# A change to a kernel

A Trainium2 kernel in Tile for eight cores. Each change is traced through the code before it is run; then its result is given, and at the end why.

## The inputs

From the reference program:

~~~python
D_MODEL = 1024
BATCH = 1
SEQ = 2048
DEPTH = 1
CHUNK = 64
D_MIX = D_MODEL
HEAD_DIM = 64
N_HEADS_A = 8
N_HEADS_B = 8
D_A = N_HEADS_A * HEAD_DIM
D_B = N_HEADS_B * HEAD_DIM
SG_BLOCK = 128
Q_BLOCK = 128
D_FF = 2816
CONV_W = 3
EPS = 1e-6
D_IN = 2 * D_A + 3 * D_B + N_HEADS_B
kernel_name = "hymba_gmlp_fox_convffn"
_drawn_inputs = setup_float32
def setup_float32(seed: int = 0) -> dict:
    key = jax.random.key(0)
    ks = jax.random.split(key, 14)
    L = DEPTH
    nrm = jax.random.normal
    return {
        "x": nrm(ks[0], (BATCH, SEQ, D_MODEL), jnp.float32),
        "norm_mix_g": 1.0 + 0.02 * nrm(ks[1], (L, D_MODEL), jnp.float32),
        "w_in": nrm(ks[2], (L, D_MODEL, D_IN), jnp.float32) * D_MODEL ** -0.5,
        "f_bias": 3.0 + 0.5 * nrm(ks[3], (L, N_HEADS_B), jnp.float32),
        "sg_ln_g": 1.0 + 0.02 * nrm(ks[4], (L, N_HEADS_A, HEAD_DIM), jnp.float32),
        "sg_w": nrm(ks[5], (L, N_HEADS_A, SG_BLOCK, SG_BLOCK), jnp.float32) * SG_BLOCK ** -0.5,
        "sg_b": 1.0 + 0.1 * nrm(ks[6], (L, N_HEADS_A, SG_BLOCK), jnp.float32),
        "w_out": nrm(ks[7], (L, D_MIX, D_MODEL), jnp.float32) * D_MIX ** -0.5,
        "norm_ffn_g": 1.0 + 0.02 * nrm(ks[8], (L, D_MODEL), jnp.float32),
        "w_up": nrm(ks[9], (L, D_MODEL, 2 * D_FF), jnp.float32) * D_MODEL ** -0.5,
        "w_conv": nrm(ks[10], (L, CONV_W, 2 * D_FF), jnp.float32) * CONV_W ** -0.5,
        "b_conv": 0.02 * nrm(ks[11], (L, 2 * D_FF), jnp.float32),
        "w_down": nrm(ks[12], (L, D_FF, D_MODEL), jnp.float32) * D_FF ** -0.5,
        "norm_final_g": 1.0 + 0.02 * nrm(ks[13], (D_MODEL,), jnp.float32),
    }
def setup_float32(seed=0):
    import zlib
    import numpy as np
    out = dict(_drawn_inputs(seed))
    spreads = {}
    factors = {'norm_mix_g': 3.347,
     'sg_ln_g': 7.966,
     'norm_ffn_g': 12.255,
     'b_conv': 24.799,
     'norm_final_g': 20.645,
     'sg_b': 2.865}
    for name, (base, spread) in spreads.items():
        noise = np.random.default_rng([zlib.crc32(name.encode()), seed]).standard_normal(out[name].shape)
        drawn = base * np.exp(spread * noise) if base else spread * noise
        out[name] = __import__('jax').numpy.asarray(drawn.astype(out[name].dtype))
    for name, factor in factors.items():
        out[name] = (out[name] * factor).astype(out[name].dtype)
    return out
def setup_inputs():
    return {k: jnp.asarray(v).astype(jnp.bfloat16) for k, v in setup_float32(0).items()}
~~~

## The kernel

This version passes the check below. Lines that stand in the diff are not repeated here, as marked.

~~~python
import numpy as np
import concourse.bass as bass
from concourse import mybir
BF = mybir.dt.bfloat16
F32 = mybir.dt.float32
AF = mybir.ActivationFunctionType
ALU = mybir.AluOpType
AX = mybir.AxisListType
NEG = -1.0e30
EPS = 1e-6
GROUPS = [list(range(8))]
NJ = 22
# ... lines 13 to 30 stand in the diff
    SYNC = mybir.DependencyInfo(mybir.DependencyClass.Sync, mybir.DependencyReason.DATA)
    def gate(dma, on):
        tc.add_manual_dep(dma.ins, on.ins.name, SYNC, reason="pace the weight loads")
    cpool_cm = tc.sbuf_pool(name="const", bufs=1)
    cpool = cpool_cm.__enter__()
    big_cm = tc.sbuf_pool(name="big", bufs=1)
# ... lines 37 to 44 stand in the diff
    w_up += [big.tile([128, 8, 2, 256], BF, name=f"w_up{c}", offset=LATE + 8192 * (c - 8)) for c in range(8, 11)]
    x2 = big.tile([128, 2, 1024], F32, name="x2", offset=X2)
    prm_a = cpool.tile([128, 24], F32, name="prm_a")
    prm_b = cpool.tile([128, 88], F32, name="prm_b")
    prm_c = cpool.tile([128, 88], F32, name="prm_c")
    gfin = cpool.tile([128, 1024], BF, name="gfin")
    eps = cpool.tile([128, 1], F32, name="eps")
    mhalf = cpool.tile([128, 2], F32, name="mhalf")
    h2T = cpool.tile([128, 8, 258], BF, name="h2T")
# ... lines 54 to 104 stand in the diff
        q_snd = big.tile([64, 8, 256], BF, name="q_snd", offset=LATE + 10272)
# ... lines 106 to 146 stand in the diff
                         start=(k == 0), stop=(k == 7))
        V.tensor_tensor(out=fa[:], in0=fps[:, 0:16].rearrange("p (m h) -> p m h", m=2),
                        in1=fb[:].unsqueeze(1).to_broadcast([128, 2, 8]), op=ALU.add)
        S.activation(out=fe[:], in_=fa[:], func=AF.Abs)
        S.activation(out=fe[:], in_=fe[:], func=AF.Exp, scale=-1.0)
        S.activation(out=fe[:], in_=fe[:], func=AF.Ln, bias=1.0)
# ... lines 153 to 165 stand in the diff
        r2 = sp.tile([24, 256], F32, name="r2")
        V.tensor_copy(out=ch[:], in_=cps[0:24, 0:256])
# ... lines 168 to 187 stand in the diff
                        src = ps[64 * e:64 * e + 64, (c - 1) * 256:(c + 1) * 256].rearrange("p (c t) -> p c t", c=2)
                        dst = sv[:, e, c - 1:c + 1, :]
                        if e == 0:
                            S.activation(out=dst, in_=src, func=AF.Copy, scale=0.125 if w == 0 else 1.0)
                        else:
                            V.tensor_scalar(out=dst, in0=src, scalar1=0.125 if w == 0 else 1.0, scalar2=None, op0=ALU.mult)
        with tc.collective(replica_groups=GROUPS, shared_outs=[qT[:], kT[:], vr[:]], sems=2) as cc:
            s_qk, s_v = cc.sems
            n = cc.remote_dma_broadcast_einops(
                kT[67:70, :].rearrange("p (r t) -> p r t", r=8), c_snd[:], remote_sem=s_qk, rearrange="R (S a) t -> S a R t")
            nv = cc.remote_dma_broadcast_einops(
                vr[:].rearrange("p (r m) d -> p r (m d)", r=8), v_snd[:].rearrange("p s m d -> p s (m d)"),
                remote_sem=s_v, rearrange="R p S f -> S p R f")
            n += cc.remote_dma_broadcast_einops(
                qT[0:64, :].rearrange("p (r t) -> p r t", r=8), q_snd[:], remote_sem=s_qk, rearrange="R p S f -> S p R f")
            n += cc.remote_dma_broadcast_einops(
# ... lines 204 to 388 stand in the diff
                    in0=tp[:, 512 * hh:512 * hh + 512].rearrange("p (k t) -> p k t", k=4),
# ... lines 390 to 403 stand in the diff
                              in_=halo_r[:].rearrange("p r f -> p (r f)")[:, bass.ds(pid * 16, 16)].rearrange("p (k t) -> p k t", k=8))
            acc = pp.tile([128, 1024], F32, name="acc", tag="acc", bufs=2)
            acts = []
            def down(j, at):
                for nn in range(2):
                    T.matmul(acc[:, nn * 512:(nn + 1) * 512], lhsT=at[:], rhs=w_dn[j // 2][:, j % 2, nn * 512:(nn + 1) * 512],
                             start=(j == 0), stop=(j == NJ - 1))
            for j in range(NJ):
                ps = pp.tile([128, 512], F32, name="up", tag="up", bufs=4)
                for a in range(2):
                    for k in range(8):
                        T.matmul(ps[:, a * 256:a * 256 + 130], lhsT=w_up[j // 2][:, k, a, (j % 2) * 128:(j % 2) * 128 + 128],
                                 rhs=h2T[:, k, m * 128:m * 128 + 130], start=(k == 0), stop=(k == 7))
                ts = []
                for a in range(2):
                    c = a * NJ + j
                    y = fp.tile([128, 128], F32, name=f"y{a}", tag=f"y{a}", bufs=3)
                    b0 = a * 256
                    S.activation(out=y[:], in_=ps[:, b0 + 2:b0 + 130], func=AF.Identity,
                                 bias=prm_c[:, 44 + c:45 + c], scale=prm_c[:, c:c + 1])
                    V.scalar_tensor_tensor(out=y[:], in0=ps[:, b0 + 1:b0 + 129], scalar=prm_b[:, 44 + c:45 + c], in1=y[:],
                                           op0=ALU.mult, op1=ALU.add)
                    z = fp.tile([128, 128], BF if a else F32, name=f"z{a}", tag=f"z{a}", bufs=3)
                    V.scalar_tensor_tensor(out=z[:], in0=ps[:, b0:b0 + 128], scalar=prm_b[:, c:c + 1], in1=y[:],
                                           op0=ALU.mult, op1=ALU.add)
                    ts.append(z)
                sg = fp.tile([128, 128], BF, name="sg", tag="sg", bufs=3)
                S.activation(out=sg[:], in_=ts[0][:], func=AF.Silu)
                at = fp.tile([128, 128], BF, name="at", tag="at", bufs=4)
                P.tensor_tensor(out=at[:], in0=sg[:], in1=ts[1][:], op=ALU.mult)
                acts.append(at)
                if j >= 2:
                    down(j - 2, acts[j - 2])
            down(NJ - 2, acts[NJ - 2])
            down(NJ - 1, acts[NJ - 1])
            x3 = fp.tile([128, 1024], F32, name="x3", tag="x3", bufs=2)
            jk = fp.tile([128, 1024], BF, name="jk", tag="jk", bufs=1)
            sf = fp.tile([128, 1], F32, name="sf", tag="sf", bufs=2)
            V.tensor_tensor(out=x3[:], in0=acc[:], in1=x2[:, m, :], op=ALU.add)
            S.activation(out=jk[:], in_=x3[:], func=AF.Square, accum_out=sf[:])
            V.tensor_scalar(out=sf[:], in0=sf[:], scalar1=1.0 / 1024, scalar2=EPS, op0=ALU.mult, op1=ALU.add)
            P.tensor_tensor(out=sf[:], in0=sf[:], in1=mhalf[:, 0:1], op=ALU.pow)
            y = fp.tile([128, 1024], BF, name="yo", tag="yo", bufs=2)
            V.scalar_tensor_tensor(out=y[:], in0=x3[:], scalar=sf[:], in1=gfin[:], op0=ALU.mult, op1=ALU.mult)
            with tc.collective(replica_groups=GROUPS, shared_outs=[o_all[m][:]], sems=1) as cc:
                (s_f,) = cc.sems
                n = cc.remote_dma_broadcast_einops(o_all[m][:], y[:], remote_sem=s_f, repeat="R p f -> S p R f")
                cc.wait_inc(s_f, n, acquire=[o_all[m][:]])
            nc.sync.dma_start(out=out[0].rearrange("(r m p) c -> m p r c", m=2, p=128)[m], in_=o_all[m][:])
    big_cm.__exit__(None, None, None)
    cpool_cm.__exit__(None, None, None)
~~~

## The check

Each version is built for the chip and then run in the instruction-level simulator with its race detector on. The run must end, and the outputs must be finite and agree with the reference within bounds. A version can fail by a data race, a semaphore race, a deadlock, NaN or inf, wrong values, a read of memory that it has not written, or a refusal by the build. The simulator fills memory that was never written with NaN and refuses most reads of bytes that still belong to an earlier tile. Tile gives a tile its slot at its first write; tiles of one tag take their slots in the order in which the code first writes them, while other ready work may be reordered; a deadlock over slots is found when the kernel is built. The race detector takes semaphore waits and drains, with what follows from them, as order. Queue order serves between TensorE's matmuls and transposes, except in the row-tile case below; on another engine it does not order a compute instruction's write after an earlier compute instruction's read, whatever the distance. It also counts as data races, when nothing orders them, two engines on one PSUM bank and 32-partition quadrant, reads included; two matmuls from different row tiles of one tiling mode into one bank and quadrant; and two Pool instructions in which different Q7 cores both read or both write the same 16 partitions, the cores being counted from each operand's start partition. A wait on an engine's compute instruction covers its earlier compute instructions. Most reads of SBUF or PSUM bytes last written under another tensor's name are refused, padding included.

## Change 1, to the kernel above

~~~diff
--- before.py
+++ after.py
@@ -13,18 +13,20 @@
 DFF = 2816
 def input_shard_spec():
     return {"x": (None, ("core_a", "core_b", "hbm"), None)}
-def _consts():
-    i = np.arange(128)
-    ident = np.eye(128, dtype=np.float32)
-    mask_ts = np.where(i[None, :] > i[:, None], NEG, 0.0).astype(np.float32)
-    mask_st = np.where(i[:, None] > i[None, :], NEG, 0.0).astype(np.float32)
-    negtri = np.where(i[:, None] <= i[None, :], -1.0, 0.0).astype(np.float32)
-    negone = -np.ones((128, 128), np.float32)
-    sel = np.zeros((128, 4), np.float32)
-    for a in range(3):
-        sel[:, a] = (i % 3 == a)
-    return np.concatenate([ident, mask_ts, mask_st, negtri, negone, sel], axis=1)
 def kernel(tc, ins, outs):
+    ET = mybir.EngineType
+    with tc.manual_schedule(engines={ET.PE, ET.Activation, ET.DVE, ET.SP}):
+        _kernel(tc, ins, outs)
+def _merge(a, b, lead=1):
+    n, res, done = max(len(a) - lead, 1), [], 0
+    for x, f in enumerate(a):
+        res.append(f)
+        if x + 1 >= lead:
+            upto = len(b) * (x + 2 - lead) // (n + 1)
+            res += b[done:upto]
+            done = max(done, upto)
+    return res + b[done:]
+def _kernel(tc, ins, outs):
     nc = tc.nc
     out = outs[0]
     V, S, P, T = nc.vector, nc.scalar, nc.gpsimd, nc.tensor
@@ -37,8 +39,9 @@
     big = big_cm.__enter__()
     WO, LATE, X2 = 45056, 45056 + 16384, 45056 + 16384 + 24576
     xs = cpool.tile([128, 2, 1024], BF, name="xs")
-    cf = cpool.tile([128, 644], F32, name="cf")
-    cb = cpool.tile([128, 384], BF, name="cb")
+    ident = cpool.tile([128, 128], BF, name="ident")
+    mask_ts = cpool.tile([128, 128], BF, name="mask_ts")
+    mask_st = cpool.tile([128, 128], BF, name="mask_st")
     w_out = big.tile([128, 8, 1024], BF, name="w_out", offset=WO)
     o_all = [big.tile([128, 8, 1024], BF, name=f"o_all{m}", offset=WO) for m in range(2)]
     w_up = [cpool.tile([128, 8, 2, 256], BF, name=f"w_up{c}") for c in range(8)]
@@ -54,51 +57,52 @@
     halo_s = cpool.tile([128, 16], BF, name="halo_s")
     halo_r = cpool.tile([128, 9, 16], BF, name="halo_r")
     w_vf = big.tile([128, 8, 520], BF, name="w_vf", offset=0)
-    w_qk = big.tile([128, 8, 1024], BF, name="w_qk", offset=8320)
-    w_ua = big.tile([128, 8, 1024], BF, name="w_ua", offset=8320 + 16384)
-    PT = [
-        big.tile([128, 16, 512], BF, name="PT0", offset=0),
-        big.tile([128, 12, 512], BF, name="PT1", offset=16384),
-    ]
+    w_qk = [big.tile([128, 8, 512], BF, name=f"w_qk{w}", offset=8320 + 8192 * w) for w in range(2)]
+    w_ua = [big.tile([128, 8, 512], BF, name=f"w_ua{w}", offset=8320 + 16384 + 8192 * w) for w in range(2)]
+    PT = [big.tile([128, 4096], BF, name=f"PT{e}", offset=8192 * e) for e in range(2)]
     w_dn = [big.tile([128, 2, 1024], BF, name=f"w_dn{c}", offset=4096 * c) for c in range(11)]
-    nc.sync.dma_start(out=xs[:, 0, :], in_=ins["x"][0, 0:128, :])
-    nc.scalar.dma_start(out=xs[:, 1, :], in_=ins["x"][0, 128:256, :])
-    ctab = nc.inline_tensor(_consts(), name="ctab")
-    nc.scalar.dma_start(out=cf[:], in_=ctab[:, :])
+    for m in range(2):
+        nc.sync.dma_start(out=xs[:, m, :], in_=ins["x"][0, m * 128:(m + 1) * 128, :])
     w_in = ins["w_in"][0].rearrange("(k p) c -> p k c", p=128)
     nc.sync.dma_start(out=w_vf[:], in_=w_in[:, :, 2048:2568])
+    for w in range(2):
+        nc.sync.dma_start(out=w_qk[w][:], in_=w_in[:, :, 1024 + 512 * w:1536 + 512 * w])
+    for w in (1, 0):
+        nc.sync.dma_start(out=w_ua[w][:], in_=w_in[:, :, 512 * w:512 * w + 512])
     with tc.sbuf_pool(name="st1", bufs=1) as sp, tc.psum_pool(name="psA", bufs=1) as pp:
-        def big_ps(name):
-            return pp.tile([128, 1024], F32, name=name, tag="S", bufs=3)
-        def sml_ps(name, dt=F32):
-            n = 512 if dt == F32 else 1024
-            return pp.tile([128, n], dt, name=name, tag="T", bufs=2)
+        def ps_a(name, dt=F32):
+            return pp.tile([128, 1024 if dt == F32 else 2048], dt, name=name, tag="A", bufs=2)
+        def ps_b(name):
+            return pp.tile([128, 512], F32, name=name, tag="B", bufs=2)
+        def ps_t(name, dt=F32):
+            return pp.tile([128, 512 if dt == F32 else 1024], dt, name=name, tag="T", bufs=2)
         prm_in_a = sp.tile([24, 128], BF, name="prm_in_a")
         prm_in_b = sp.tile([88, 128], BF, name="prm_in_b")
         prm_in_c = sp.tile([88, 128], BF, name="prm_in_c")
         fb = sp.tile([128, 8], BF, name="fb")
+        sel = sp.tile([24, 3], F32, name="sel")
+        ones = sp.tile([128, 128], F32, name="ones")
+        negtri = sp.tile([128, 128], F32, name="negtri")
+        negone = sp.tile([128, 128], F32, name="negone")
         lng = big.tile([128, 512], BF, name="lng", offset=LATE + 20544)
         sgw = big.tile([128, 8, 128], BF, name="sgw", offset=LATE + 21568)
         r8 = lambda ap: ap.rearrange("(k p) -> k p", p=128)
-        nc.scalar.dma_start(out=prm_in_a[0:8, :], in_=r8(ins["norm_mix_g"][0]))
-        nc.scalar.dma_start(out=prm_in_a[8:16, :], in_=r8(ins["norm_ffn_g"][0]))
-        nc.scalar.dma_start(out=prm_in_a[16:24, :], in_=ins["sg_b"][0])
-        nc.scalar.dma_start(out=fb[:], in_=ins["f_bias"][0].partition_broadcast(128))
-        for h in range(2):
-            nc.sync.dma_start(out=w_qk[:, 4 * h:4 * h + 4, :], in_=w_in[:, 4 * h:4 * h + 4, 1024:2048])
-        nc.scalar.dma_start(out=sgw[:], in_=ins["sg_w"][0].rearrange("h t s -> t h s"))
-        nc.scalar.dma_start(out=lng[:], in_=ins["sg_ln_g"][0].rearrange("h d -> (h d)").partition_broadcast(128))
-        for h in range(2):
-            nc.sync.dma_start(out=w_ua[:, 4 * h:4 * h + 4, :], in_=w_in[:, 4 * h:4 * h + 4, 0:1024])
-        nc.scalar.dma_start(out=prm_in_b[0:44, :], in_=r8(ins["w_conv"][0, 0]))
-        nc.scalar.dma_start(out=prm_in_b[44:88, :], in_=r8(ins["w_conv"][0, 1]))
-        nc.scalar.dma_start(out=prm_in_c[0:44, :], in_=r8(ins["w_conv"][0, 2]))
-        nc.scalar.dma_start(out=prm_in_c[44:88, :], in_=r8(ins["b_conv"][0]))
-        nc.scalar.dma_start(out=gfin[:], in_=ins["norm_final_g"][:].partition_broadcast(128))
         S.preload_act_table_set("natural_log_exp_and_others")
+        V.memset(ones[:], 1.0)
+        V.memset(negone[:], -1.0)
         V.memset(eps[:], EPS)
         V.memset(mhalf[:], -0.5)
-        V.memset(halo_r[:, 0, :], 0.0)
+        P.affine_select(out=ident[:], in_=ones[:], pattern=[[-1, 128]], compare_op=ALU.is_equal, fill=0.0, base=0,
+                        channel_multiplier=1)
+        P.dma_start(out=prm_in_a[0:8, :], in_=r8(ins["norm_mix_g"][0]))
+        P.dma_start(out=prm_in_a[8:16, :], in_=r8(ins["norm_ffn_g"][0]))
+        P.dma_start(out=prm_in_a[16:24, :], in_=ins["sg_b"][0])
+        P.dma_start(out=fb[:], in_=ins["f_bias"][0].partition_broadcast(128))
+        P.affine_select(out=negtri[:], in_=negone[:], pattern=[[1, 128]], compare_op=ALU.is_ge, fill=0.0, base=0,
+                        channel_multiplier=-1)
+        sel_np = (np.arange(24)[:, None] % 3 == np.arange(3)[None, :]).astype(np.float32)
+        P.dma_start(out=sel[:], in_=nc.inline_tensor(sel_np, name="sel_tab")[:, :])
+        P.dma_start(out=sgw[:], in_=ins["sg_w"][0].rearrange("h t s -> t h s"))
         qT = big.tile([128, 2048], BF, name="qT", offset=LATE)
         kT = big.tile([128, 2048], BF, name="kT", offset=LATE + 4096)
         vr = big.tile([128, 16, 65], BF, name="vr", offset=LATE + 8192)
@@ -106,41 +110,46 @@
         k_snd = big.tile([64, 8, 256], BF, name="k_snd", offset=LATE + 14368)
         c_snd = sp.tile([24, 256], BF, name="c_snd")
         v_snd = big.tile([128, 8, 2, 65], BF, name="v_snd", offset=LATE + 18464)
-        V.memset(qT[64:70, :], 1.0)
-        V.memset(qT[64:67, :], 0.0)
-        V.memset(kT[64:70, :], 1.0)
-        P.memset(v_snd[:], 1.0)
-        ident = cb[:, 0:128]
-        V.tensor_copy(out=cb[:], in_=cf[:, 0:384])
+        P.memset(qT[64:70, :], 1.0)
+        P.memset(qT[64:67, :], 0.0)
+        P.memset(kT[64:70, :], 1.0)
+        P.memset(v_snd[:, :, :, 64:65], 1.0)
+        zeros = sp.tile([128, 128], BF, name="zeros")
+        V.memset(zeros[:], 0.0)
+        V.memset(halo_r[:, 0, :], 0.0)
+        P.affine_select(out=mask_ts[:], in_=zeros[:], pattern=[[-1, 128]], compare_op=ALU.is_ge, fill=NEG, base=0,
+                        channel_multiplier=1)
+        P.affine_select(out=mask_st[:], in_=zeros[:], pattern=[[1, 128]], compare_op=ALU.is_ge, fill=NEG, base=0,
+                        channel_multiplier=-1)
         junk = sp.tile([128, 1024], BF, name="junk")
         ss = sp.tile([128, 2], F32, name="ss")
         rs = sp.tile([128, 2], F32, name="rs")
         xn = sp.tile([128, 2, 1024], BF, name="xn")
         hT = sp.tile([128, 8, 256], BF, name="hT")
+        tpa = ps_t("tpa", BF)
+        T.transpose(tpa[:, 0:24], prm_in_a[:], ident[0:24, 0:24])
         for m in range(2):
             S.activation(out=junk[:], in_=xs[:, m, :], func=AF.Square, accum_out=ss[:, m:m + 1])
             S.activation(out=rs[:, m:m + 1], in_=ss[:, m:m + 1], func=AF.Ln, bias=eps[:], scale=1.0 / 1024)
             S.activation(out=rs[:, m:m + 1], in_=rs[:, m:m + 1], func=AF.Exp, scale=-0.5)
+        for m in range(2):
             V.tensor_scalar(out=xn[:, m, :], in0=xs[:, m, :], scalar1=rs[:, m:m + 1], scalar2=None, op0=ALU.mult)
-        tpa = sml_ps("tpa", BF)
-        T.transpose(tpa[:, 0:24], prm_in_a[:], ident[0:24, 0:24])
-        V.tensor_copy(out=prm_a[:], in_=tpa[:, 0:24])
-        g_mix = prm_a[:, 0:8]
-        for m in range(2):
-            tp = sml_ps("tpx", BF)
+            if m == 0:
+                V.tensor_copy(out=prm_a[:], in_=tpa[:, 0:24])
+            tp = ps_b("tpx")[:].bitcast(BF)
             for k in range(8):
-                T.transpose(tp[:, k * 128:(k + 1) * 128], xn[:, m, k * 128:(k + 1) * 128], ident)
+                T.transpose(tp[:, k * 128:(k + 1) * 128], xn[:, m, k * 128:(k + 1) * 128], ident[:])
             for hh in range(2):
                 V.tensor_tensor(
                     out=hT[:, 4 * hh:4 * hh + 4, m * 128:(m + 1) * 128],
                     in0=tp[:, 512 * hh:512 * hh + 512].rearrange("p (k t) -> p k t", k=4),
-                    in1=g_mix[:, 4 * hh:4 * hh + 4].unsqueeze(2).to_broadcast([128, 4, 128]),
+                    in1=prm_a[:, 4 * hh:4 * hh + 4].unsqueeze(2).to_broadcast([128, 4, 128]),
                     op=ALU.mult,
                 )
         ls = sp.tile([128, 2, 8], F32, name="ls")
         fa = sp.tile([128, 2, 8], F32, name="fa")
         fe = sp.tile([128, 2, 8], F32, name="fe")
-        fps = sml_ps("fps")
+        fps = ps_t("fps")
         for m in range(2):
             for k in range(8):
                 T.matmul(fps[:, m * 8:m * 8 + 8], lhsT=hT[:, k, m * 128:(m + 1) * 128], rhs=w_vf[:, k, 512:520],
@@ -153,13 +162,17 @@
         V.scalar_tensor_tensor(out=ls[:], in0=fa[:], scalar=0.0, in1=fe[:], op0=ALU.min, op1=ALU.subtract)
         ls3 = sp.tile([128, 2, 8, 3], F32, name="ls3")
         V.tensor_copy(out=ls3[:], in_=ls[:].unsqueeze(3).to_broadcast([128, 2, 8, 3]))
-        negtri, negone = cf[:, 384:512], cf[:, 512:640]
-        cps = sml_ps("cps")
+        for m in range(2):
+            ps = ps_b("vps")
+            for k in range(8):
+                T.matmul(ps[:], lhsT=hT[:, k, m * 128:(m + 1) * 128], rhs=w_vf[:, k, 0:512], start=(k == 0), stop=(k == 7))
+            S.copy(out=v_snd[:, :, m, 0:64], in_=ps[:].rearrange("p (h d) -> p h d", h=8))
+        cps = ps_t("cps")
         l0 = ls3[:, 0].rearrange("p h a -> p (h a)")
         l1 = ls3[:, 1].rearrange("p h a -> p (h a)")
-        T.matmul(cps[0:24, 0:128], lhsT=l0, rhs=negtri, start=True, stop=True)
-        T.matmul(cps[0:24, 128:256], lhsT=l0, rhs=negone, start=True, stop=False)
-        T.matmul(cps[0:24, 128:256], lhsT=l1, rhs=negtri, start=False, stop=True)
+        T.matmul(cps[0:24, 0:128], lhsT=l0, rhs=negtri[:], start=True, stop=True)
+        T.matmul(cps[0:24, 128:256], lhsT=l0, rhs=negone[:], start=True, stop=False)
+        T.matmul(cps[0:24, 128:256], lhsT=l1, rhs=negtri[:], start=False, stop=True)
         ch = sp.tile([24, 256], BF, name="ch")
         cm = sp.tile([24, 256], BF, name="cm")
         r1 = sp.tile([24, 256], F32, name="r1")
@@ -168,20 +181,15 @@
         V.tensor_tensor(out=r1[:], in0=cps[0:24, 0:256], in1=ch[:], op=ALU.subtract)
         V.tensor_copy(out=cm[:], in_=r1[:])
         V.tensor_tensor(out=r2[:], in0=r1[:], in1=cm[:], op=ALU.subtract)
-        V.tensor_scalar(out=r1[:], in0=ch[:], scalar1=cf[0:24, 640:641], scalar2=None, op0=ALU.mult)
-        V.scalar_tensor_tensor(out=r1[:], in0=cm[:], scalar=cf[0:24, 641:642], in1=r1[:], op0=ALU.mult, op1=ALU.add)
-        V.scalar_tensor_tensor(out=c_snd[:], in0=r2[:], scalar=cf[0:24, 642:643], in1=r1[:], op0=ALU.mult, op1=ALU.add)
-        for m in range(2):
-            ps = sml_ps("vps")
-            for k in range(8):
-                T.matmul(ps[:], lhsT=hT[:, k, m * 128:(m + 1) * 128], rhs=w_vf[:, k, 0:512], start=(k == 0), stop=(k == 7))
-            S.copy(out=v_snd[:, :, m, 0:64], in_=ps[:].rearrange("p (h d) -> p h d", h=8))
+        V.tensor_scalar(out=r1[:], in0=ch[:], scalar1=sel[:, 0:1], scalar2=None, op0=ALU.mult)
+        V.scalar_tensor_tensor(out=r1[:], in0=cm[:], scalar=sel[:, 1:2], in1=r1[:], op0=ALU.mult, op1=ALU.add)
+        V.scalar_tensor_tensor(out=c_snd[:], in0=r2[:], scalar=sel[:, 2:3], in1=r1[:], op0=ALU.mult, op1=ALU.add)
         for w, snd in ((0, q_snd), (1, k_snd)):
-            ps = big_ps("qkps")
+            ps = ps_a("qkps")
             sv = snd[:].rearrange("p (c e) t -> p e c t", e=2)
             for c in range(4):
                 for k in range(8):
-                    T.matmul(ps[:, c * 256:(c + 1) * 256], lhsT=w_qk[:, k, w * 512 + c * 128:w * 512 + (c + 1) * 128],
+                    T.matmul(ps[:, c * 256:(c + 1) * 256], lhsT=w_qk[w][:, k, c * 128:(c + 1) * 128],
                              rhs=hT[:, k, :], start=(k == 0), stop=(k == 7))
                 if c % 2 == 1:
                     for e in range(2):
@@ -204,185 +212,218 @@
                 kT[0:64, :].rearrange("p (r t) -> p r t", r=8), k_snd[:], remote_sem=s_qk, rearrange="R p S f -> S p R f")
             cc.wait_inc(s_qk, n, acquire=[qT[:], kT[:]])
             cc.wait_inc(s_v, nv, acquire=[vr[:]])
+        P.dma_start(out=lng[:], in_=ins["sg_ln_g"][0].rearrange("h d -> (h d)").partition_broadcast(128))
+        P.dma_start(out=prm_in_b[0:44, :], in_=r8(ins["w_conv"][0, 0]))
+        P.dma_start(out=prm_in_b[44:88, :], in_=r8(ins["w_conv"][0, 1]))
+        P.dma_start(out=prm_in_c[0:44, :], in_=r8(ins["w_conv"][0, 2]))
+        P.dma_start(out=prm_in_c[44:88, :], in_=r8(ins["b_conv"][0]))
+        P.dma_start(out=gfin[:], in_=ins["norm_final_g"][:].partition_broadcast(128))
+        nm3 = sp.tile([128, 16, 128], BF, name="nm3")
+        P.memset(nm3[:], 0.0)
         u = sp.tile([128, 2, 512], BF, name="u")
         va = big.tile([128, 2, 512], F32, name="va", offset=X2)
         cen = big.tile([128, 2, 512], F32, name="cen", offset=X2 + 4096)
         vn = sp.tile([128, 2, 512], BF, name="vn")
         for half, dst in ((1, va), (0, u)):
-            ps = big_ps("uaps")
             for m in range(2):
+                ps = ps_b("uaps")
                 for k in range(8):
-                    T.matmul(ps[:, m * 512:(m + 1) * 512], lhsT=hT[:, k, m * 128:(m + 1) * 128],
-                             rhs=w_ua[:, k, half * 512:(half + 1) * 512], start=(k == 0), stop=(k == 7))
-                S.activation(out=dst[:, m, :], in_=ps[:, m * 512:(m + 1) * 512], func=AF.Gelu)
+                    T.matmul(ps[:], lhsT=hT[:, k, m * 128:(m + 1) * 128], rhs=w_ua[half][:, k, :], start=(k == 0), stop=(k == 7))
+                S.activation(out=dst[:, m, :], in_=ps[:], func=AF.Gelu)
+        S.preload_act_table_set("natural_log_exp_and_others")
         hv = lambda t: t[:].rearrange("p m (h d) -> p (m h) d", d=64)
         mu = sp.tile([128, 16], F32, name="mu")
         var = sp.tile([128, 16], F32, name="var")
+        wT = sp.tile([128, 8, 128], BF, name="wT")
         V.tensor_reduce(out=mu[:], in_=hv(va), axis=AX.X, op=ALU.add)
         V.tensor_scalar(out=mu[:], in0=mu[:], scalar1=1.0 / 64, scalar2=None, op0=ALU.mult)
-        V.tensor_tensor(out=hv(cen), in0=hv(va), in1=mu[:].unsqueeze(2).to_broadcast([128, 16, 64]), op=ALU.subtract)
+        P.tensor_tensor(out=hv(cen), in0=hv(va), in1=mu[:].unsqueeze(2).to_broadcast([128, 16, 64]), op=ALU.subtract)
         P.tensor_tensor(out=va[:], in0=cen[:], in1=cen[:], op=ALU.mult)
-        V.tensor_reduce(out=var[:], in_=hv(va), axis=AX.X, op=ALU.add)
-        S.activation(out=var[:], in_=var[:], func=AF.Ln, bias=eps[:], scale=1.0 / 64)
-        S.activation(out=var[:], in_=var[:], func=AF.Exp, scale=-0.5)
         P.tensor_tensor(out=cen[:], in0=cen[:], in1=lng[:].unsqueeze(1).to_broadcast([128, 2, 512]), op=ALU.mult)
-        V.tensor_tensor(out=hv(vn), in0=hv(cen), in1=var[:].unsqueeze(2).to_broadcast([128, 16, 64]), op=ALU.mult)
-        for src, dst in ((prm_in_b, prm_b), (prm_in_c, prm_c)):
-            tpb = sml_ps("tpb", BF)
-            T.transpose(tpb[:, 0:88], src[:], ident[0:88, 0:88])
-            S.copy(out=dst[:], in_=tpb[:, 0:88])
-        wT = sp.tile([128, 8, 128], BF, name="wT")
-        tpw = sml_ps("tpw", BF)
-        for h in range(8):
-            T.transpose(tpw[:, h * 128:(h + 1) * 128], sgw[:, h, :], ident)
-        S.copy(out=wT[:].rearrange("p h t -> p (h t)"), in_=tpw[:])
-        V.memset(wT[64:128, :, 0:64], 0.0)
-        mx = big_ps("mx")
-        outa = sp.tile([128, 2, 512], BF, name="outa")
-        for h in range(8):
-            T.matmul(mx[:, h * 128:(h + 1) * 128], lhsT=wT[:, h, :], rhs=vn[:, :, 64 * h:64 * h + 64], start=True, stop=True)
-            V.scalar_tensor_tensor(
-                out=outa[:, :, 64 * h:64 * h + 64], in0=mx[:, h * 128:(h + 1) * 128].rearrange("p (m d) -> p m d", m=2),
-                scalar=prm_a[:, 16 + h:17 + h], in1=u[:, :, 64 * h:64 * h + 64], op0=ALU.add, op1=ALU.mult)
-        mixT = sp.tile([128, 8, 256], BF, name="mixT")
-        for m in range(2):
-            tp = sml_ps("tpo", BF)
-            for k in range(4):
-                T.transpose(tp[:, k * 128:(k + 1) * 128], outa[:, m, k * 128:(k + 1) * 128], ident)
-            S.copy(out=mixT[:, 0:4, m * 128:(m + 1) * 128], in_=tp[:, 0:512].rearrange("p (k t) -> p k t", k=4))
+        def sg_var():
+            V.tensor_reduce(out=var[:], in_=hv(va), axis=AX.X, op=ALU.add)
+            S.activation(out=var[:], in_=var[:], func=AF.Ln, bias=eps[:], scale=1.0 / 64)
+            S.activation(out=var[:], in_=var[:], func=AF.Exp, scale=-0.5)
+            P.tensor_tensor(out=hv(vn), in0=hv(cen), in1=var[:].unsqueeze(2).to_broadcast([128, 16, 64]), op=ALU.mult)
+        def sg_wT():
+            tpw = ps_t("tpw", BF)
+            for h in range(8):
+                T.transpose(tpw[:, h * 128:(h + 1) * 128], sgw[:, h, :], ident[:])
+            V.tensor_copy(out=wT[:].rearrange("p h t -> p (h t)"), in_=tpw[:])
+            P.memset(wT[64:128, :, 0:64], 0.0)
+        def conv_prm():
+            tpb = ps_t("tpb", BF)
+            T.transpose(tpb[:, 0:88], prm_in_b[:], ident[0:88, 0:88])
+            T.transpose(tpb[:, 128:216], prm_in_c[:], ident[0:88, 0:88])
+            V.tensor_copy(out=prm_b[:], in_=tpb[:, 0:88])
+            V.tensor_copy(out=prm_c[:], in_=tpb[:, 128:216])
         pre = sp.tile([128, 8], F32, name="pre")
         tot = sp.tile([128, 8], F32, name="tot")
-        ones8 = sp.tile([128, 8], F32, name="ones8")
-        V.memset(ones8[:], 1.0)
-        V.memset(pre[:], 0.0)
+        selr = sp.tile([128, 128], F32, name="selr")
+        negO = sp.tile([128, 8], F32, name="negO")
+        negO16 = sp.tile([128, 8, 2], F32, name="negO16")
+        P.memset(pre[:], 0.0)
+        P.memset(selr[64:70, :], 1.0)
+        P.memset(selr[64:67, :], 0.0)
         V.tensor_copy(out=tot[64:70, :], in_=kT[64:70, :].rearrange("p (r t) -> p r t", r=8)[:, :, 255])
-        V.tensor_tensor_scan(out=pre[64:70, 1:8], data0=ones8[64:70, 0:7], data1=tot[64:70, 0:7], initial=0.0,
+        V.tensor_tensor_scan(out=pre[64:70, 1:8], data0=ones[64:70, 0:7], data1=tot[64:70, 0:7], initial=0.0,
                              op0=ALU.mult, op1=ALU.add)
-        selr = sp.tile([128, 128], F32, name="selr")
-        V.memset(selr[64:70, :], 1.0)
-        V.memset(selr[64:67, :], 0.0)
-        ops = sml_ps("ops")
+        ops = ps_t("ops")
         T.matmul(ops[:, 0:8], lhsT=selr[64:70, :], rhs=pre[64:70, :], start=True, stop=True)
-        negO = sp.tile([128, 8], F32, name="negO")
         V.tensor_copy(out=negO[:], in_=ops[:, 0:8])
-        negO16 = sp.tile([128, 8, 2], F32, name="negO16")
         V.tensor_copy(out=negO16[:], in_=negO[:].unsqueeze(2).to_broadcast([128, 8, 2]))
         nO16 = negO16[:].rearrange("p r m -> p (r m)")
-        nm3 = sp.tile([128, 4, 4, 128], BF, name="nm3")
-        P.memset(nm3[:], 0.0)
         o_snd = sp.tile([128, 16, 64], BF, name="o_snd")
-        mask_ts, mask_st = cb[:, 128:256], cb[:, 256:384]
         reduces = []
-        for G in range(4):
-            nm = sp.tile([128, 4], F32, name="nm", tag="nm", bufs=2)
-            for il in range(4):
-                i = 4 * G + il
-                pm = sp.tile([128, 16], F32, name="pm", tag="pm", bufs=2)
-                ncol = (i + 1) * 128
-                for c0 in range(0, ncol, 1024):
-                    c1 = min(c0 + 1024, ncol)
-                    ps = big_ps("p1")
-                    for d0 in range(c0, c1, 512):
-                        d1 = min(d0 + 512, c1)
-                        diag = d1 == ncol
-                        T.matmul(ps[:, d0 - c0:d1 - c0], lhsT=qT[0:70, i * 128:(i + 1) * 128], rhs=kT[0:70, d0:d1],
-                                 start=True, stop=not diag)
-                        if diag:
-                            T.matmul(ps[:, ncol - 128 - c0:ncol - c0], lhsT=ident, rhs=mask_ts, start=False, stop=True)
-                    nb = (c1 - c0) // 128
-                    r = V.tensor_reduce(out=pm[:, c0 // 128:c1 // 128],
-                                        in_=ps[:, 0:c1 - c0].rearrange("p (b s) -> p b s", b=nb), axis=AX.X, op=ALU.max)
-                    reduces.append((c1 - c0, r))
-                pj = sp.tile([128, 16], F32, name="pj", tag="pj", bufs=2)
-                V.tensor_tensor(out=pj[:, 0:i + 1], in0=pm[:, 0:i + 1], in1=nO16[:, 0:i + 1], op=ALU.add)
-                V.tensor_reduce(out=nm[:, il:il + 1], in_=pj[:, 0:i + 1], axis=AX.X, op=ALU.max, negate=True)
-            e1 = sp.tile([128, 4], F32, name="e1", tag="e1", bufs=2)
-            e2 = sp.tile([128, 4], F32, name="e2", tag="e2", bufs=2)
-            V.tensor_copy(out=nm3[:, G, :, 0], in_=nm[:])
-            V.tensor_tensor(out=e1[:], in0=nm[:], in1=nm3[:, G, :, 0], op=ALU.subtract)
-            V.tensor_copy(out=nm3[:, G, :, 1], in_=e1[:])
-            V.tensor_tensor(out=e2[:], in0=e1[:], in1=nm3[:, G, :, 1], op=ALU.subtract)
-            V.tensor_copy(out=nm3[:, G, :, 2], in_=e2[:])
-            tpm = sml_ps("tpm", BF)
-            for il in range(4):
-                T.transpose(tpm[:, il * 128:(il + 1) * 128], nm3[:, G, il, :], ident)
-            V.tensor_copy(out=qT[64:67, G * 512:(G + 1) * 512], in_=tpm[0:3, 0:512])
-            pt = PT[(G + 1) % 2]
-            for r in range(2 * G + 2):
-                ps = big_ps("p2")
-                for e in range(2):
-                    b = 2 * r + e
-                    t0 = max(b * 128, G * 512)
-                    diag = b >= 4 * G
-                    o0 = e * 512 + t0 - G * 512
-                    T.matmul(ps[:, o0:e * 512 + 512], lhsT=kT[0:70, b * 128:(b + 1) * 128], rhs=qT[0:70, t0:(G + 1) * 512],
+        def pass1(g):
+            pm = sp.tile([128, 2, 16], F32, name="pm", tag="pm", bufs=2)
+            P.memset(pm[:], NEG)
+            items = []
+            for il in range(2):
+                i = 2 * g + il
+                nblk = i + 1
+                cuts = [0, nblk] if nblk <= 8 else [0, (nblk + 1) // 2, nblk]
+                for b0, b1 in zip(cuts[:-1], cuts[1:]):
+                    items.append((il, i, b0, b1))
+            def chunk(il, i, b0, b1, last):
+                ps = ps_a("p1")
+                n = (b1 - b0) * 128
+                for d0 in range(0, n, 512):
+                    d1 = min(d0 + 512, n)
+                    diag = b1 == i + 1 and d1 == n
+                    T.matmul(ps[:, d0:d1], lhsT=qT[0:70, i * 128:(i + 1) * 128], rhs=kT[0:70, b0 * 128 + d0:b0 * 128 + d1],
                              start=True, stop=not diag)
                     if diag:
-                        T.matmul(ps[:, o0:o0 + 128], lhsT=ident, rhs=mask_st, start=False, stop=True)
-                    if diag:
-                        S.activation(out=pt[:, b, t0 - G * 512:512], in_=ps[:, o0:e * 512 + 512], func=AF.Exp,
-                                     bias=negO[:, r:r + 1])
-                if 2 * r < 4 * G:
-                    S.activation(out=pt[:, 2 * r:2 * r + 2, :], in_=ps[:].rearrange("p (b t) -> p b t", b=2), func=AF.Exp,
-                                 bias=negO[:, r:r + 1])
-            ov = sml_ps("ov")
-            for il in range(4):
-                i = 4 * G + il
-                for b in range(i + 1):
-                    T.matmul(ov[:, il * 65:il * 65 + 65], lhsT=pt[:, b, il * 128:(il + 1) * 128], rhs=vr[:, b, :],
-                             start=(b == 0), stop=(b == i))
-            rec = sp.tile([128, 4], F32, name="rec", tag="rec", bufs=2)
-            ov4 = ov[:, 0:260].rearrange("p (i d) -> p i d", i=4)
-            V.reciprocal(out=rec[:], in_=ov4[:, :, 64])
-            V.tensor_tensor(out=o_snd[:, 4 * G:4 * G + 4, :], in0=ov4[:, :, 0:64],
-                            in1=rec[:].unsqueeze(2).to_broadcast([128, 4, 64]), op=ALU.mult)
+                        T.matmul(ps[:, n - 128:n], lhsT=ident[:], rhs=mask_ts[:], start=False, stop=True)
+                r = V.tensor_reduce(out=pm[:, il, b0:b1], in_=ps[:, 0:n].rearrange("p (b s) -> p b s", s=128), axis=AX.X,
+                                    op=ALU.max)
+                reduces.append((n, r))
+                if last:
+                    nk = 2 * g + 2
+                    pj = sp.tile([128, 2, 16], F32, name="pj", tag="pj", bufs=2)
+                    nm = sp.tile([128, 2], F32, name="nm", tag="nm", bufs=2)
+                    V.tensor_tensor(out=pj[:, :, 0:nk], in0=pm[:, :, 0:nk],
+                                    in1=nO16[:, 0:nk].unsqueeze(1).to_broadcast([128, 2, nk]), op=ALU.add)
+                    V.tensor_reduce(out=nm[:], in_=pj[:, :, 0:nk], axis=AX.X, op=ALU.max, negate=True)
+                    V.tensor_copy(out=nm3[:, 2 * g:2 * g + 2, 0], in_=nm[:])
+                    V.tensor_tensor(out=nm3[:, 2 * g:2 * g + 2, 1], in0=nm[:], in1=nm3[:, 2 * g:2 * g + 2, 0], op=ALU.subtract)
+            return [lambda it=it, last=(x == len(items) - 1): chunk(*it, last) for x, it in enumerate(items)]
+        def rowmax(g):
+            tpm = ps_t("tpm", BF)
+            for il in range(2):
+                T.transpose(tpm[:, il * 128:(il + 1) * 128], nm3[:, 2 * g + il, :], ident[:])
+            V.tensor_copy(out=qT[64:66, g * 256:(g + 1) * 256], in_=tpm[0:2, 0:256])
+        def pass2(g):
+            pt = PT[g % 2]
+            def pair(r):
+                ps = ps_b("p2")
+                q0 = g * 256
+                if r < g:
+                    for e in range(2):
+                        b = 2 * r + e
+                        T.matmul(ps[:, e * 256:(e + 1) * 256], lhsT=kT[0:70, b * 128:(b + 1) * 128], rhs=qT[0:70, q0:q0 + 256],
+                                 start=True, stop=True)
+                    n = 512
+                else:
+                    b = 2 * r
+                    T.matmul(ps[:, 0:256], lhsT=kT[0:70, b * 128:(b + 1) * 128], rhs=qT[0:70, q0:q0 + 256], start=True, stop=False)
+                    T.matmul(ps[:, 0:128], lhsT=ident[:], rhs=mask_st[:], start=False, stop=True)
+                    T.matmul(ps[:, 256:384], lhsT=kT[0:70, (b + 1) * 128:(b + 2) * 128], rhs=qT[0:70, q0 + 128:q0 + 256],
+                             start=True, stop=False)
+                    T.matmul(ps[:, 256:384], lhsT=ident[:], rhs=mask_st[:], start=False, stop=True)
+                    n = 384
+                S.activation(out=pt[:, r * 512:r * 512 + n], in_=ps[:, 0:n], func=AF.Exp, bias=negO[:, r:r + 1])
+            return [lambda r=r: pair(r) for r in range(g + 1)]
+        def pv(g):
+            pt = PT[g % 2]
+            st = {}
+            def part(il, b0, b1):
+                if not st:
+                    st["ov"] = ps_t("ov")
+                ov = st["ov"]
+                i = 2 * g + il
+                for b in range(b0, b1):
+                    o0 = b * 256 + (il * 128 if b < 2 * g + 1 else 0)
+                    T.matmul(ov[:, il * 65:il * 65 + 65], lhsT=pt[:, o0:o0 + 128], rhs=vr[:, b, :], start=(b == 0), stop=(b == i))
+                if il == 1 and b1 == i + 1:
+                    rec = sp.tile([128, 2], F32, name="rec", tag="rec", bufs=2)
+                    ov2 = ov[:, 0:130].rearrange("p (i d) -> p i d", i=2)
+                    V.reciprocal(out=rec[:], in_=ov2[:, :, 64])
+                    V.tensor_tensor(out=o_snd[:, 2 * g:2 * g + 2, :], in0=ov2[:, :, 0:64],
+                                    in1=rec[:].unsqueeze(2).to_broadcast([128, 2, 64]), op=ALU.mult)
+            res = []
+            for il in range(2):
+                n = 2 * g + il + 1
+                res += [lambda il=il, b=b, n=n: part(il, b, min(b + 4, n)) for b in range(0, n, 4)]
+            return res
+        outa = sp.tile([128, 2, 512], BF, name="outa")
+        mixT = sp.tile([128, 8, 256], BF, name="mixT")
+        def sg_mix():
+            mx = ps_a("mx")
+            for h in range(8):
+                T.matmul(mx[:, h * 128:(h + 1) * 128], lhsT=wT[:, h, :], rhs=vn[:, :, 64 * h:64 * h + 64], start=True, stop=True)
+            for h in range(8):
+                V.scalar_tensor_tensor(
+                    out=outa[:, :, 64 * h:64 * h + 64], in0=mx[:, h * 128:(h + 1) * 128].rearrange("p (m d) -> p m d", m=2),
+                    scalar=prm_a[:, 16 + h:17 + h], in1=u[:, :, 64 * h:64 * h + 64], op0=ALU.add, op1=ALU.mult)
+        def sg_out():
+            tp = ps_a("tpo", BF)
+            for m in range(2):
+                for k in range(4):
+                    T.transpose(tp[:, m * 512 + k * 128:m * 512 + (k + 1) * 128], outa[:, m, k * 128:(k + 1) * 128], ident[:])
+            for m in range(2):
+                V.tensor_copy(out=mixT[:, 0:4, m * 128:(m + 1) * 128],
+                              in_=tp[:, m * 512:m * 512 + 512].rearrange("p (k t) -> p k t", k=4))
+        first = pass1(7)
+        for f in first + [sg_wT]:
+            f()
+        fill = {6: [conv_prm], 5: [sg_var], 0: [sg_mix, sg_out]}
+        for g in range(7, -1, -1):
+            ahead = (pass1(g - 1) if g else []) + fill.get(g, [])
+            p2, p3 = pass2(g), pv(g + 1) if g < 7 else []
+            rest = [lambda: rowmax(g)] + _merge(p2, p3, 1)
+            for f in _merge(ahead, rest, 1):
+                f()
+        for f in pv(0):
+            f()
         o_rcv = sp.tile([128, 2, 8, 64], BF, name="o_rcv")
         with tc.collective(replica_groups=GROUPS, shared_outs=[o_rcv[:]], sems=1) as cc:
             (s_o,) = cc.sems
             n = cc.remote_dma_broadcast_einops(
                 o_rcv[:], o_snd[:].rearrange("p (s m) d -> p s m d", s=8), remote_sem=s_o, rearrange="R p S m d -> S p m R d")
-            wt = cc.wait_inc(s_o, n, acquire=[o_rcv[:]])
-        up_g = ins["w_up"][0].rearrange("(k p) (a c) -> p k a c", p=128, a=2)
-        dn = ins["w_down"][0].rearrange("(j p) c -> p j c", p=128)
-        wo = ins["w_out"][0].rearrange("(k p) c -> p k c", p=128)
-        loads = [(w_out[:, 0:4, :], wo[:, 0:4, :]), (w_out[:, 4:8, :], wo[:, 4:8, :])]
-        for c in range(11):
-            for a in range(2):
-                loads.append((w_up[c][:, :, a, :], up_g[:, :, a, 256 * c:256 * c + 256]))
-        total = sum(cst for cst, _ in reduces)
-        acc, gi, n_gated = 0, 0, 18
-        marks = []
-        for cst, r in reduces:
-            marks.append((acc / total, r))
-            acc += cst
-        for li, (dst, src) in enumerate(loads):
-            d = nc.sync.dma_start(out=dst, in_=src)
-            frac = li / n_gated
-            if frac < 1.0:
-                on = [r for f, r in marks if f <= frac][-1]
-                gate(d, on)
-        for c in range(11):
-            nc.sync.dma_start(out=w_dn[c][:], in_=dn[:, 2 * c:2 * c + 2, :])
-        ss2 = sp.tile([128, 2], F32, name="ss2")
+            cc.wait_inc(s_o, n, acquire=[o_rcv[:]])
+        ss2 = sp.tile([128, 2, 2], F32, name="ss2")
         rs2 = sp.tile([128, 2], F32, name="rs2")
-        for m in (1, 0):
-            tp = sml_ps("tpo2", BF)
+        wps = [ps_a("wo") for _ in range(2)]
+        def proj(m, k0, k1):
+            for nn in range(2):
+                for k in range(k0, k1):
+                    T.matmul(wps[m][:, nn * 512:(nn + 1) * 512], lhsT=mixT[:, k, m * 128:(m + 1) * 128],
+                             rhs=w_out[:, k, nn * 512:(nn + 1) * 512], start=(k == 0), stop=(k == 7))
+        for m in range(2):
+            proj(m, 0, 4)
+        tp = ps_t("tpo2", BF)
+        for m in range(2):
             for k in range(4):
-                T.transpose(tp[:, k * 128:(k + 1) * 128], o_rcv[:, m, 2 * k:2 * k + 2, :].rearrange("p r d -> p (r d)"), ident)
-            V.tensor_copy(out=mixT[:, 4:8, m * 128:(m + 1) * 128], in_=tp[:, 0:512].rearrange("p (k t) -> p k t", k=4))
-            ps = big_ps("wo")
+                T.transpose(tp[:, m * 512 + k * 128:m * 512 + (k + 1) * 128],
+                            o_rcv[:, m, 2 * k:2 * k + 2, :].rearrange("p r d -> p (r d)"), ident[:])
+            arrive = V.tensor_copy(out=mixT[:, 4:8, m * 128:(m + 1) * 128],
+                                   in_=tp[:, m * 512:m * 512 + 512].rearrange("p (k t) -> p k t", k=4))
+        for m in range(2):
+            proj(m, 4, 8)
             for nn in range(2):
-                for k in range(8):
-                    T.matmul(ps[:, nn * 512:(nn + 1) * 512], lhsT=mixT[:, k, m * 128:(m + 1) * 128],
-                             rhs=w_out[:, k, nn * 512:(nn + 1) * 512], start=(k == 0), stop=(k == 7))
-            V.tensor_tensor(out=x2[:, m, :], in0=ps[:], in1=xs[:, m, :], op=ALU.add)
-            S.activation(out=junk[:], in_=x2[:, m, :], func=AF.Square, accum_out=ss2[:, m:m + 1])
-            S.activation(out=rs2[:, m:m + 1], in_=ss2[:, m:m + 1], func=AF.Ln, bias=eps[:], scale=1.0 / 1024)
+                c = slice(nn * 512, nn * 512 + 512)
+                V.tensor_tensor(out=x2[:, m, c], in0=wps[m][:, c], in1=xs[:, m, c], op=ALU.add)
+                S.activation(out=junk[:, c], in_=x2[:, m, c], func=AF.Square, accum_out=ss2[:, m, nn:nn + 1])
+            V.tensor_tensor(out=rs2[:, m:m + 1], in0=ss2[:, m, 0:1], in1=ss2[:, m, 1:2], op=ALU.add)
+            S.activation(out=rs2[:, m:m + 1], in_=rs2[:, m:m + 1], func=AF.Ln, bias=eps[:], scale=1.0 / 1024)
             S.activation(out=rs2[:, m:m + 1], in_=rs2[:, m:m + 1], func=AF.Exp, scale=-0.5)
+        S.preload_act_table_set("silu_and_others")
+        for m in range(2):
             V.tensor_scalar(out=xn[:, m, :], in0=x2[:, m, :], scalar1=rs2[:, m:m + 1], scalar2=None, op0=ALU.mult)
-            tp = sml_ps("tph", BF)
+            tp = ps_t("tph", BF)
             for k in range(8):
-                T.transpose(tp[:, k * 128:(k + 1) * 128], xn[:, m, k * 128:(k + 1) * 128], ident)
+                T.transpose(tp[:, k * 128:(k + 1) * 128], xn[:, m, k * 128:(k + 1) * 128], ident[:])
             for hh in range(2):
                 V.tensor_tensor(
                     out=h2T[:, 4 * hh:4 * hh + 4, 2 + m * 128:2 + (m + 1) * 128],
@@ -390,14 +431,38 @@
                     in1=prm_a[:, 8 + 4 * hh:12 + 4 * hh].unsqueeze(2).to_broadcast([128, 4, 128]),
                     op=ALU.mult,
                 )
-            if m == 1:
-                V.tensor_copy(out=halo_s[:].rearrange("p (k t) -> p k t", k=8), in_=h2T[:, :, 256:258])
-                with tc.collective(replica_groups=GROUPS, shared_outs=[halo_r[:]], sems=1) as cc:
-                    (s_h,) = cc.sems
-                    n = cc.remote_dma_broadcast_einops(halo_r[:, 1:9, :], halo_s[:], remote_sem=s_h, repeat="R p f -> S p R f")
-                    cc.wait_inc(s_h, n, acquire=[halo_r[:]])
+        P.tensor_copy(out=halo_s[:].rearrange("p (k t) -> p k t", k=8), in_=h2T[:, :, 256:258])
+        with tc.collective(replica_groups=GROUPS, shared_outs=[halo_r[:]], sems=1) as cc:
+            (s_h,) = cc.sems
+            n = cc.remote_dma_broadcast_einops(halo_r[:, 1:9, :], halo_s[:], remote_sem=s_h, repeat="R p f -> S p R f")
+            cc.wait_inc(s_h, n, acquire=[halo_r[:]])
+        up_g = ins["w_up"][0].rearrange("(k p) (a c) -> p k a c", p=128, a=2)
+        dn = ins["w_down"][0].rearrange("(j p) c -> p j c", p=128)
+        wo = ins["w_out"][0].rearrange("(k p) c -> p k c", p=128)
+        early = [(w_out[:, 2 * h:2 * h + 2, :], wo[:, 2 * h:2 * h + 2, :]) for h in range(4)]
+        ups = [[(w_up[c][:, :, a, :], up_g[:, :, a, 256 * c:256 * c + 256]) for a in range(2)] for c in range(11)]
+        n_early = 4
+        for c in range(n_early):
+            early += ups[c]
+        total = sum(cst for cst, _ in reduces)
+        acc, marks = 0, []
+        for cst, r in reduces:
+            marks.append((acc / total, r))
+            acc += cst
+        for li, (dst, src) in enumerate(early):
+            d = nc.sync.dma_start(out=dst, in_=src)
+            gate(d, [r for f, r in marks if f <= li / len(early)][-1])
+        late = []
+        for c in range(11):
+            if n_early + c < 11:
+                late += ups[n_early + c]
+            late.append((w_dn[c][:], dn[:, 2 * c:2 * c + 2, :]))
+        for li, (dst, src) in enumerate(late):
+            d = nc.sync.dma_start(out=dst, in_=src)
+            if li == 0:
+                gate(d, arrive)
     pid = nc.vector.partition_id()
-    with tc.sbuf_pool(name="ffn", bufs=1) as fp, tc.psum_pool(name="psB", bufs=1) as pp:
+    with tc.sbuf_pool(name="ffn", bufs=1, reuse_waits="tile") as fp, tc.psum_pool(name="psB", bufs=1, reuse_waits="tile") as pp:
         for m in (1, 0):
             if m == 0:
                 V.tensor_copy(out=h2T[:, :, 0:2],
~~~

### Trace

**Step 1. Diff in order.**
- Wrapper: `tc.manual_schedule(engines={PE, Activation, DVE, SP})`; `_merge` interleaves two lists of closures.
- Constants: `cf`, `cb` go; `ident`, `mask_ts`, `mask_st`, `negtri` come from `P.affine_select`, and `sel` from a Pool DMA.
- `w_qk` and `w_ua` are split by column half; `PT` becomes two `[128, 4096]` tiles.
- PSUM tags become A (2 × 2 banks), B (2 × 1) and T (2 × 1).
- Parameter DMAs move to the Pool queue; several memsets move to Pool.
- The vps matmuls move before cps; `uaps` now uses tag B.
- Attention goes from 4 groups of 512 queries to 8 groups of 256, run from 7 down to 0, with a two-term row maximum.
- The output projection is split into `proj(m, 0, 4)` and `proj(m, 4, 8)`.
- Weight loads (`early`, `late`) now stand after the halo collective.
- The FFN pools take `reuse_waits="tile"`.

**Step 2. Constants.** `ident` keeps 1.0 where p − j = 0. `negtri` keeps −1 where j − p ≥ 0, equal to the old `i[:, None] <= i[None, :]`. `mask_ts` fills NEG where p < j and `mask_st` where j < p; both agree with `_consts`. `ones`, `negone` and `zeros` are memset before their reads. `sel[:, a]` has 24 partitions, matching `ch`.

**Step 3. PSUM space and order.** A takes 4096 bytes × 2 = 4 banks; B takes 2 and T takes 2. The sum is 8, exactly PSUM. `ps_a("tpo", BF)` is 2048 × 2 = 4096 bytes, and `ps_b("tpx")[:].bitcast(BF)` gives 1024 columns, the range that 8 transposes of 128 fill. Both fit.

**Step 4. Accumulation groups.** The Trainium skill's PSUM page says that a `first_mm` matmul clears bits over the whole bank and quadrants, not data. Could `ov` lose a sum? `pv` lists every part of il = 0 before il = 1, so the first group has ended when the second one's `start` comes. In the diagonal `pair`, columns 0:256 are finished, mask included, before 256:384 starts. Neither group is reopened.

**Step 5. Pass 1 by hand.** For g = 7, i = 15: nblk = 16, cuts 0, 8, 16. The second chunk has n = 1024; d1 = 1024 is diagonal and the mask goes to 896:1024, inside that bank. For i = 8: cuts 0, 5, 9; the first chunk has n = 640 in pieces 512 and 128, and the second has n = 512 with its mask at 384:512. For i = 0: n = 128, mask at 0:128. Block 2g+1 is not computed for il = 0, yet `pj` reads it; `P.memset(pm[:], NEG)` closes that.

**Step 6. Row maximum.** `nm3` is memset whole; terms 0 and 1 are written by the last chunk of a group. `rowmax` writes `qT[64:66]`, and row 66 stays 0. Does dropping the third term alter values? The same subtracted number enters the numerator and the ones column of `vr`, so the residue cancels in the division.

**Step 7. Merge and slots.** At g = 7, `rest` is `rowmax(7)` plus 8 pairs; `pass1(7)` has already run. At g = 6, T holds `tpm` and then `ov`; `tpb` takes the slot that `tpm` leaves once its DVE copy, earlier in DVE order, has run. `pass2(g)` writes `PT[g % 2]` while `pv(g+1)` reads the other tile; `pv(g+1)` ends within iteration g, before `pass2(g-1)` reuses it. At g = 0, `ahead` is `sg_mix, sg_out`, and `_merge` still returns every rest item through `res + b[done:]`. No slot cycle shows.

**Step 8. PT addressing.** `o0 = b * 256 + il * 128` for b ≤ 2g, and `b * 256` for b = 2g+1. For g = 7, b = 15 this is 3840:3968, within the written 3584:3968. Every column read has been written by that group's `S.activation`.

**Step 9. Sends and received rows.** `P.memset(v_snd[:, :, :, 64:65], 1.0)` writes only the ones column, while `S.copy` writes 0:64 for both m and all heads; the whole tile is covered before the broadcast.

**Step 10. Who writes `w_out` before `proj` reads it?** The new projection has, in `proj`, `rhs=w_out[:, k, nn * 512:(nn + 1) * 512]`, and `for m in range(2): proj(m, 0, 4)` follows `o_rcv` at once. The removed block held `loads = [(w_out[:, 0:4, :], ...), (w_out[:, 4:8, :], ...)]` and its `nc.sync.dma_start` loop, both before the old `ps = big_ps("wo")` matmuls. Its replacement, `early = [(w_out[:, 2 * h:2 * h + 2, :], wo[...]) for h in range(4)]`, stands after `proj(m, 4, 8)`, after the h2T transposes and after the halo collective. The early printed SP loads are only `xs`, `w_vf`, `w_qk` and `w_ua`.

**Step 11. Could dependency tracking put the DMA first all the same?** Tile records hazards from access history in traced order. When the first `proj` matmul is traced, `w_out` has no write in its history, so the matmul has nothing to wait for. The later DMA becomes a write after a read and must wait for those matmuls. `gate` adds only edges from the DMA to earlier reduces; it adds none from the matmul to the DMA. Manual scheduling of PE and SP keeps each one's order; it does not reverse a traced read and write. So each `w_out` read precedes its only load.

**Step 12. Are other bytes valid at that address?** `WO` = 45056. The last earlier overlay, `w_ua[1]`, ends at 8320 + 32768 = 41088. `o_all` shares WO but is written only in the FFN. Nothing has written 45056:61440 when `proj` runs; the simulator has NaN there, or Tile finds a tile read before its first write has given it a place. In both cases it is an unwritten read.

**Step 13. Remaining places.** `w_up` and `w_dn` are read only in the FFN, traced after their loads. `x2` overlays `va` and `cen`, whose last reader is the `vn` multiply. `late` is gated on `arrive`, which is defined earlier. What `reuse_waits="tile"` does is not shown.

**Step 14. Weighing.** The attention rewrite holds by hand. The read of `w_out` before its only load is certain on every schedule. A builder could report the same fault as an ordering cycle, since the tile gets its slot at a write that waits for the read, or as a refusal; or NaN could be what is first noticed. The forecast is a read of memory that was never written, at `proj(0, 0, 4)`.

Verdict before the run: it reads memory that it has not written, or goes out of bounds (chance of passing: 4 in 100).

### Result

The version read memory that it had not written, or went out of bounds.

~~~text
concourse.bass_interp.WorkerFailure: Worker process crashed during simulation: 1 (exit code 1), 2 (exit code 1), 3 (exit code 1), 4 (exit code 1), 5 (exit code 1), 6 (exit code 1), 7 (exit code 1), 8 (exit code 1)
Worker 1 raised RuntimeError: Attempt to read data for sbuf tensor w_out_106 (id: 10) accessed memory that's uninitialized
(The other workers' errors are in this exception's `raised`, and on stderr.)
~~~

## Trying a fix

Steps 10 to 12 found this fault. The message's `w_out_106` is the tile `w_out`, first read by `proj(0, 0, 4)`. Its four loads in `early` must be traced before that read. `late` can stay behind, since its gate needs `arrive`.

~~~diff
--- before.py
+++ after.py
@@ -393,4 +393,20 @@
                 o_rcv[:], o_snd[:].rearrange("p (s m) d -> p s m d", s=8), remote_sem=s_o, rearrange="R p S m d -> S p m R d")
             cc.wait_inc(s_o, n, acquire=[o_rcv[:]])
+        up_g = ins["w_up"][0].rearrange("(k p) (a c) -> p k a c", p=128, a=2)
+        dn = ins["w_down"][0].rearrange("(j p) c -> p j c", p=128)
+        wo = ins["w_out"][0].rearrange("(k p) c -> p k c", p=128)
+        early = [(w_out[:, 2 * h:2 * h + 2, :], wo[:, 2 * h:2 * h + 2, :]) for h in range(4)]
+        ups = [[(w_up[c][:, :, a, :], up_g[:, :, a, 256 * c:256 * c + 256]) for a in range(2)] for c in range(11)]
+        n_early = 4
+        for c in range(n_early):
+            early += ups[c]
+        total = sum(cst for cst, _ in reduces)
+        acc, marks = 0, []
+        for cst, r in reduces:
+            marks.append((acc / total, r))
+            acc += cst
+        for li, (dst, src) in enumerate(early):
+            d = nc.sync.dma_start(out=dst, in_=src)
+            gate(d, [r for f, r in marks if f <= li / len(early)][-1])
         ss2 = sp.tile([128, 2, 2], F32, name="ss2")
         rs2 = sp.tile([128, 2], F32, name="rs2")
@@ -437,20 +453,4 @@
             n = cc.remote_dma_broadcast_einops(halo_r[:, 1:9, :], halo_s[:], remote_sem=s_h, repeat="R p f -> S p R f")
             cc.wait_inc(s_h, n, acquire=[halo_r[:]])
-        up_g = ins["w_up"][0].rearrange("(k p) (a c) -> p k a c", p=128, a=2)
-        dn = ins["w_down"][0].rearrange("(j p) c -> p j c", p=128)
-        wo = ins["w_out"][0].rearrange("(k p) c -> p k c", p=128)
-        early = [(w_out[:, 2 * h:2 * h + 2, :], wo[:, 2 * h:2 * h + 2, :]) for h in range(4)]
-        ups = [[(w_up[c][:, :, a, :], up_g[:, :, a, 256 * c:256 * c + 256]) for a in range(2)] for c in range(11)]
-        n_early = 4
-        for c in range(n_early):
-            early += ups[c]
-        total = sum(cst for cst, _ in reduces)
-        acc, marks = 0, []
-        for cst, r in reduces:
-            marks.append((acc / total, r))
-            acc += cst
-        for li, (dst, src) in enumerate(early):
-            d = nc.sync.dma_start(out=dst, in_=src)
-            gate(d, [r for f, r in marks if f <= li / len(early)][-1])
         late = []
         for c in range(11):
~~~

The four `w_out` loads are now traced before `proj`, so each matmul waits for its load. Their gates name reduces that are already traced, and no earlier overlay reaches `WO`, so no cycle or new space arises. `late` keeps its place after `arrive`. The main risk is a fault that the crash hid in the projection, the halo exchange or the FFN pools with `reuse_waits="tile"`; a pass is likely. Chance of passing: 82 in 100.

The patched version passed the check.

The pass confirms that tracing `early` ahead of `proj` cures the fault; the patched version was not run on a chip. "Its four loads in `early` must be traced before that read" is too strong: `proj(0, 0, 4)` reads k = 0 to 3, which the first two load. The other two need only precede `proj(0, 4, 8)`. The eight `w_up` loads moved too, which this fault did not require and no run tested alone. Of the change, only the place of the `early` loads after the halo collective is given up.

## Why change 1 failed

The deciding rule is how Tile tracks dependencies: hazards come from the access history as instructions are traced, so a read waits only for writes already in it. Before the change, the `loads` loop stood ahead of the "wo" matmuls, which put the write first.

A chip would be harmed too (not run): the matmuls would multiply by whatever SBUF held, and `x2` and the output would be wrong.

The trace in hindsight. The forecast was right, and for the right cause, which steps 10 to 12 give. The result settles step 14's doubt: the build went through, with no ordering cycle and no refusal, and the simulator stopped at the read itself rather than at a later NaN. Step 13's open point on `reuse_waits="tile"` touches lines that the patched version keeps, and it passed. Step 7's finding of no slot cycle agrees with that pass. The trace named no second fault, and none showed.

To carry over. When a change moves or splits a consumer, or moves the block that writes what it reads, check for each tile that the write of every slice is still traced before the first read of that slice, since Tile orders a read only after writes already traced.
